# A change to a kernel

A Trainium2 kernel in raw Bass. Each change is traced through the code before it is run; then its result is given, and at the end why.

## The inputs

From the reference program:

~~~python
D_MODEL = 1024
BATCH = 1
SEQ = 512
DEPTH = 2
N_A_LAYERS = DEPTH // 2
N_B_LAYERS = DEPTH - N_A_LAYERS
NORM_EPS = 1e-6
RWKV_HEAD = 64
RWKV_HEADS = D_MODEL // RWKV_HEAD
DECAY_LORA = max(32, int(round(1.8 * (D_MODEL ** 0.5) / 32)) * 32)
AAA_LORA = max(32, int(round(1.8 * (D_MODEL ** 0.5) / 32)) * 32)
GATE_LORA = max(32, int(round(0.6 * (D_MODEL ** 0.8) / 32)) * 32)
GN_EPS = RWKV_HEAD * 1e-5
N_SHIFT_MIX = 6
DIL_PATTERNS = ((128, 1), (512, 4), (2048, 16))
N_DIL_GROUPS = len(DIL_PATTERNS)
DIL_HEADS = 8
DIL_HEAD_DIM = 64
Q_WIDTH = N_DIL_GROUPS * DIL_HEADS * DIL_HEAD_DIM
ATTN_OUT_WIDTH = DIL_HEADS * DIL_HEAD_DIM
N_EXPERT_GROUPS = 4
EXPERTS_PER_GROUP = 4
N_EXPERTS = N_EXPERT_GROUPS * EXPERTS_PER_GROUP
TOP_K_INNER = 2
EXPERT_HIDDEN = D_MODEL // 2
kernel_name = "yoco_rwkv7_dilated_hmoe"
~~~

The reference program's inputs, by name, type and shape:

~~~text
x: float32 [1, 512, 1024]
norm_mix_g: float32 [2, 1024]
norm_ffn_g: float32 [2, 1024]
rwkv_mu: float32 [1, 6, 1024]
rwkv_w_r: float32 [1, 1024, 1024]
rwkv_w_k: float32 [1, 1024, 1024]
rwkv_w_v: float32 [1, 1024, 1024]
rwkv_w0: float32 [1, 1024]
rwkv_w1: float32 [1, 1024, 64]
rwkv_w2: float32 [1, 64, 1024]
rwkv_a0: float32 [1, 1024]
rwkv_a1: float32 [1, 1024, 64]
rwkv_a2: float32 [1, 64, 1024]
rwkv_g1: float32 [1, 1024, 160]
rwkv_g2: float32 [1, 160, 1024]
rwkv_k_k: float32 [1, 1024]
rwkv_k_a: float32 [1, 1024]
rwkv_r_k: float32 [1, 16, 64]
rwkv_ln_w: float32 [1, 1024]
rwkv_ln_b: float32 [1, 1024]
rwkv_w_o: float32 [1, 1024, 1024]
kv_norm_g: float32 [1024]
w_kv: float32 [1024, 3072]
attn_w_q: float32 [1, 1024, 1536]
attn_w_o: float32 [1, 512, 1024]
moe_w_grp: float32 [2, 1024, 4]
moe_b_grp: float32 [2, 4]
moe_w_exp: float32 [2, 1024, 16]
moe_b_exp: float32 [2, 16]
moe_w_gate: float32 [2, 16, 1024, 512]
moe_w_up: float32 [2, 16, 1024, 512]
moe_w_down: float32 [2, 16, 512, 1024]
final_norm_g: float32 [1024]
~~~

## The kernel

This version passes the check below. Parts that the changes do not touch are left out, as marked.

~~~python
import concourse.bass as bass
from concourse import mybir
from contextlib import ExitStack
fp32 = mybir.dt.float32
i32 = mybir.dt.int32
fp32r = mybir.dt.float32r
ALU = mybir.AluOpType
ACT = mybir.ActivationFunctionType
AX = mybir.AxisListType
P = 128
T = 512
D = 1024
J = T // P
KT = D // P
HD = 64
H = D // HD
LORA = 64
GLORA = 160
C = 64
# ... lines 20 to 27 left out
        self.eng, self.sem, self.base, self.n = eng, sem, 0, 0
# ... lines 29 to 32 left out
    def wait(self):
        self.eng.wait_ge(self.sem, self.base + self.n)
# ... lines 35 to 38 left out
        self.before, self.per = self.base + self.n, per
# ... lines 40 to 59 left out
def rwkv_project(nc, io, g, rw):
    with Scope(nc, "project") as s:
# ... lines 62 to 83 left out
        bank = g["bank"]
# ... lines 85 to 100 left out
        def _(sp):
# ... lines 102 to 109 left out
            for at, src in rows:
                sp.dma_start(parrow[at:at + src.shape[0], :], src).then_inc(par_in, 16)
# ... lines 112 to 140 left out
        def _(pe):
# ... lines 142 to 157 left out
            for i, (name, mu) in enumerate(order):
# ... lines 159 to 164 left out
                if name == "g":
                    pe.wait_ge(lora_g, 48)
                    for m, (lo, n) in enumerate([(0, P), (P, GLORA - P)]):
                        b = begin(u)
                        for kt in range(KT):
                            mix(kt)
                            last = nc.tensor.matmul(b[0:n, :], g1[:, kt, lo:lo + n], x[:, kt, :], start=kt == 0, stop=kt == KT - 1)
# ... lines 172 to 306 left out
def rwkv_operands(nc, io, g, rw):
    with Scope(nc, "operands") as s:
# ... lines 309 to 312 left out
        bank = g["bank"]
# ... lines 314 to 317 left out
        def _(dve):
            ch = Chain(dve, order)
            par = g["par"]
            ch.inc(nc.vector.memset(reset[:, :], 1.0))
            ch.wait()
            ch.inc(nc.vector.memset(reset[:, 0:T:C], 0.0))
            nc.vector.tensor_scalar(omk[:, :], par[:, KA_:KA_ + KT], -1.0, 1.0, ALU.mult, ALU.add).then_inc(small, 1)
            for i in range(2):
                nc.vector.tensor_scalar(hsel[:, :, i], par[:, RK_:RK_ + KT], g["blockones"][:, HD * i:HD * i + 1], None, ALU.mult).then_inc(small, 1)
            for m in range(KT):
                nc.vector.tensor_scalar(n[:, m, :], k[:, m, :], par[:, KK_ + m:KK_ + m + 1], None, ALU.mult).then_inc(n_ok, 1)
            ch.wait()
            for m in range(KT):
                nc.vector.tensor_tensor_scan(e1[:, m, :], reset[:, :], w[:, m, :], 0.0, ALU.mult, ALU.add).then_inc(cs_ok, 1)
            for m in range(KT):
                dve.wait_ge(cs_ok, m + 1)
                nc.vector.tensor_tensor(w[:, m, :], e1[:, m, :], w[:, m, :], ALU.subtract).then_inc(ex_ok, 1)
            for m in range(KT):
                dve.wait_ge(root_ok, m + 1)
                ch.link(nc.vector.tensor_scalar(e2[:, m, :], e2[:, m, :], 1e-12, None, ALU.max))
                ch.link(nc.vector.reciprocal(e2[:, m, :], e2[:, m, :]))
                nc.vector.tensor_tensor(n[:, m, :], n[:, m, :], e2[:, m, :], ALU.mult).then_inc(nn_ok, 1)
            dve.wait_ge(sum_ok, KT)
            dve.wait_ge(small, 3)
            for m in range(KT):
                nc.vector.tensor_scalar(tmp[:, m, :], a[:, m, :], par[:, KA_ + m:KA_ + m + 1], omk[:, m:m + 1], ALU.mult, ALU.add).then_inc(rate_ok, 1)
            for m in range(KT):
                dve.wait_ge(rate_ok, m + 1)
                dve.wait_ge(n_ok, m + 1)
                nc.vector.tensor_tensor(k[:, m, :], k[:, m, :], tmp[:, m, :], ALU.mult).then_inc(k_ok, 1)
            for m in range(KT):
                dve.wait_ge(k_ok, m + 1)
                nc.vector.tensor_tensor(tmp[:, m, :], r[:, m, :], k[:, m, :], ALU.mult).then_inc(rk_ok, 1)
            for m in range(KT):
                dve.wait_ge(nn_ok, m + 1)
                last = nc.vector.scalar_tensor_tensor(out=a[:, m, :], in0=n[:, m, :], scalar=-1.0, in1=a[:, m, :], op0=ALU.mult, op1=ALU.mult)
            dve.wait_ge(bonus_mm, 1)
            nc.vector.tensor_copy(g["bonus"][:, :, :], bank[0][:, 0:J * H].rearrange("p (j h) -> p j h", j=J))
            dve.wait_ge(exp_ok, 3)
            for i in range(2):
                nc.vector.tensor_copy(rw["pc"][:, :, KT * i:KT * i + KT].rearrange("p c m -> p m c"), e1[HD * i:HD * i + HD, :, C - 1:T:C])
        @block.scalar
        def _(act):
            for m in range(KT):
                act.wait_ge(n_ok, m + 1)
                nc.scalar.activation(tmp[:, m, :], n[:, m, :], ACT.Square).then_inc(sq_ok, 1)
            for m in range(KT):
                act.wait_ge(sum_ok, m + 1)
                nc.scalar.activation(e2[:, m, :], bank[m][:, :], ACT.Sqrt).then_inc(root_ok, 1)
            act.wait_ge(ex_ok, KT)
            nc.scalar.activation(w[:, :, :], w[:, :, :], ACT.Exp, scale=DECAY).then_inc(exp_ok, 1)
            act.wait_ge(nn_ok, KT)
            nc.scalar.activation(e2[:, :, :], e1[:, :, :], ACT.Exp, scale=-DECAY).then_inc(exp_ok, 1)
            act.wait_ge(exp_ok, 2)
            nc.scalar.activation(e1[:, :, :], e1[:, :, :], ACT.Exp, scale=DECAY).then_inc(exp_ok, 1)
        @block.tensor
        def _(pe):
            for m in range(KT):
                pe.wait_ge(sq_ok, m + 1)
                nc.tensor.matmul(bank[m][:, :], g["blockones"][:, :], tmp[:, m, :], start=True, stop=True).then_inc(sum_ok, 1)
            pe.wait_ge(root_ok, KT)
            pe.wait_ge(small, 3)
            for m in range(KT):
                pe.wait_ge(rk_ok, m + 1)
                for j in range(J):
                    last = nc.tensor.matmul(bank[0][:, H * j + 2 * m:H * j + 2 * m + 2], tmp[:, m, j:T:J], hsel[:, m, :], start=True, stop=True)
            last.then_inc(bonus_mm, 1)
def rwkv_chunks(nc, io, g, rw):
    PAIRS, GP = H // 2, 4
    with Scope(nc, "chunks") as s:
        r, k, w, a, n, e1, e2, tmp = (rw[x] for x in ["r", "k", "w", "a", "n", "e1", "e2", "tmp"])
        tf = tmp[:, :, :].rearrange("p a b -> p (a b)")
        AR, BK, BKS = (tf[:, 1024 * i:1024 * i + 1024].rearrange("p (m x t) -> p m x t", m=KT, x=2) for i in range(3))
        first = s.sb("first", [P, H, 2 * C])
        second = s.sb("second", [P, H, 2 * C])
        nq = s.sb("nq", [P, PAIRS, 2, C])
        nt = s.sb("nt", [P, PAIRS, C])
        be = s.sb("be", [P, PAIRS, 2, C])
        n_diag, t_diag, q_diag = (s.sb(x, [P, PAIRS, 2 * C]) for x in ["n_diag", "t_diag", "q_diag"])
        sv = s.sb("sv", [P, H, HD])
        zv = s.sb("zv", [P, H, HD])
# ... lines 399 to 405 stand in the diff
        heads = lambda b: slice(b, H, 2)
        half = lambda b: slice(C * b, C * b + C)
        pairs = lambda gr: slice(GP * gr, GP * gr + GP)
        spread = lambda t, m: t.rearrange("p (x t) -> p x t", x=1).to_broadcast([t.shape[0], m, t.shape[1]])
        QUARTERS = [0, 2, 1, 3]
        NW, TW = [3, 4, 4, 3, 1, 2], [3, 3, 3, 3, 2]
# ... lines 412 to 417 stand in the diff
        @block.sync
        def _(sp):
            for x in ["v_in", "y_st"]:
                sp.sem_inc(sem[x], 1)
            with sp.Fori(0, NC) as c:
                wait = waiter(sp, c)
                wait("o2_done", 2, 0)
                src = io["v_dram"][bass.ds(c * C, C), :]
                sp.dma_start(sv[C:P, :, :].rearrange("p h v -> p (h v)"), src).then_inc(sem["v_in"], 16)
                sp.dma_start(zv[C:P, :, :].rearrange("p h v -> p (h v)"), src).then_inc(sem["v_in"], 16)
                wait("so_ev", 4, 4)
                sp.dma_start(io["y_dram"][bass.ds(c * C, C), :], ybuf[C:P, :, :].rearrange("p h v -> p (h v)")).then_inc(sem["y_st"], 16)
            sp.wait_ge(sem["y_st"], 16 * NC + 1)
        @block.gpsimd
        def _(pool):
            for x in ["ar_ok", "bk_ok", "bks_ok", "lh_ok", "q_ok", "dec_ok"]:
                pool.sem_inc(sem[x], 1)
            nc.gpsimd.memset(sv[0:C, :, :], 0.0).then_inc(setup, 1)
            pool.wait_ge(setup, 1)
            nc.gpsimd.memset(second[C:P, :, C:2 * C], 0.0).then_inc(setup, 1)
            pool.wait_ge(setup, 2)
            with pool.Fori(0, NC) as c:
                wait = waiter(pool, c)
                wait("t_done", 2, 0)
                wait("n_done", 2, 0)
                pool.sem_inc(turn, 1)
                at = bass.ds(c * C, C)
                nc.gpsimd.tensor_tensor(BK[:, :, 0, :], a[:, :, at], e2[:, :, at], ALU.mult).then_inc(sem["bk_ok"], 1)
                nc.gpsimd.tensor_tensor(BK[:, :, 1, :], k[:, :, at], e2[:, :, at], ALU.mult).then_inc(sem["bk_ok"], 1)
                last_decay = e1[:, :, bass.ds(c * C + (C - 1), 1)].to_broadcast([P, KT, C])
                for i in range(2):
                    wait("bk_ok", 2, i + 1)
                    pool.sem_inc(turn, 1)
                    nc.gpsimd.tensor_tensor(BKS[:, :, i, :], BK[:, :, i, :], last_decay, ALU.mult).then_inc(sem["bks_ok"], 1)
                wait("lh_ok", 2, 0)
                pool.sem_inc(turn, 1)
                nc.gpsimd.tensor_tensor(AR[:, :, 0, :], n[:, :, at], w[:, :, at], ALU.mult).then_inc(sem["ar_ok"], 1)
                nc.gpsimd.tensor_tensor(AR[:, :, 1, :], r[:, :, at], e1[:, :, at], ALU.mult).then_inc(sem["ar_ok"], 1)
                wait("ar_ok", 2, 2)
                wait("o1_done", 2, 0)
                for i in range(2):
                    pool.sem_inc(turn, 1)
                    nc.gpsimd.tensor_copy(first[0:C, 8 * i:8 * i + 8, :], AR[half(i), :, :, :].rearrange("p m x t -> p m (x t)")).then_inc(sem["lh_ok"], 1)
                    wait("lh_ok", 2, i + 1)
                wait("so_ev", 4, 0)
                for i in range(2):
                    pool.sem_inc(turn, 1)
                    nc.gpsimd.tensor_tensor(decayed[:, i::2, :], sv[0:C, i::2, :],
                                            rw["pc"][:, bass.ds(c, 1), KT * i:KT * i + KT].rearrange("p a (m x) -> p (a m) x", x=1).to_broadcast([C, KT, HD]),
                                            ALU.mult).then_inc(sem["dec_ok"], 1)
                    wait("dec_ok", 2, i + 1)
                wait("ne_ok", 2, 2)
                for gr in range(2):
                    nc.gpsimd.tensor_tensor(nq[:, pairs(gr), 1, :], nq[:, pairs(gr), 0, :], spread(g["ident2"][:, :], GP), ALU.add).then_inc(sem["q_ok"], 1)
        @block.scalar
        def _(act):
            for x in ["te_ok", "td_ok", "nd_ok", "nt_ev", "z_ev", "fe_ev_a"]:
                act.sem_inc(sem[x], 1)
            act.wait_ge(zeroed, 3)
            with act.Fori(0, NC) as c:
                wait = waiter(act, c)
                for b in range(2):
                    wait("t_done", 2, b + 1)
                    src = bank[6 + b][:, :].rearrange("p (m r k) -> p m r k", m=GP, r=2)
                    for par in range(2):
# ... lines 483 to 497 stand in the diff
                            nc.scalar.activation(nt[:, pairs(gr), :], src, ACT.Copy).then_inc(sem["nt_ev"], 1)
                for b in range(2):
                    wait("o1_done", 2, b + 1)
                    nc.scalar.activation(zv[0:C, heads(b), :], bank[4 + b][0:C, :].rearrange("p (h v) -> p h v", h=8), ACT.Copy).then_inc(sem["z_ev"], 1)
                for gr in range(2):
                    wait("fe_done", 2, gr + 1)
# ... lines 504 to 510 stand in the diff
                nc.vector.memset(t[:, :, :], 0.0).then_inc(zeroed, 1)
            dve.wait_ge(zeroed, 3)
            with dve.Fori(0, NC) as c:
                wait = waiter(dve, c)
# ... lines 515 to 532 stand in the diff
                        if 0 < lv < 5:
                            nc.vector.tensor_tensor(nq[:, at, 1, :], b[:, :, 1, :], nq[:, at, 1, :], ALU.add).then_inc(sem["nq_ev"], 1)
                        if lv < 3:
                            nc.vector.tensor_copy(nq[:, at, 0, :], b[:, :, 0, :]).then_inc(sem["nq_ev"], 1)
                        for x in range(2):
                            if lv < 4:
# ... lines 539 to 544 stand in the diff
                    nc.vector.tensor_copy(ybuf[C:P, heads(b), :], bank[4 + b][C:P, :].rearrange("p (h v) -> p h v", h=8)).then_inc(sem["yp_ev"], 1)
                for gr in range(2):
                    wait("fe_done", 2, gr + 1)
                    nc.vector.tensor_copy(second[0:C, GP * gr:GP * gr + GP, :], bank[gr][0:C, :].rearrange("p (h x) -> p h x", h=GP)).then_inc(sem["fe_ev_d"], 1)
                wait("dec_ok", 2, 2)
                wait("yp_ev", 2, 2)
                for b in range(2):
                    wait("o2_done", 2, b + 1)
                    o = bank[4 + b][:, :].rearrange("p (h v) -> p h v", h=8)
                    nc.vector.tensor_tensor(sv[0:C, heads(b), :], o[0:C, :, :], decayed[:, heads(b), :], ALU.add).then_inc(sem["so_ev"], 1)
# ... lines 555 to 561 stand in the diff
            head = lambda place: (2 * place, 0) if place < 8 else (2 * (place - 8) + 1, 1)
            flat = lambda t: t.rearrange("p x t -> p (x t)")
            with pe.Fori(0, NC) as c:
                wait = waiter(pe, c)
                wait("bks_ok", 2, 2)
                wait("te_ok", 8, 0)
                for m in range(KT):
                    ins = nc.tensor.transpose(bank[6 + m // 4][:, 128 * (m % 4):128 * (m % 4) + 128], flat(BKS[:, m, :, :]), g["ident"][:, :])
                    if m % 4 == 3:
                        ins.then_inc(sem["t_done"], 1)
                wait("ar_ok", 2, 2)
                wait("bk_ok", 2, 2)
                wait("fe_ev_d", 2, 0)
                wait("fe_ev_a", 2, 0)
                for q in QUARTERS:
                    for place in range(GP * q, GP * q + GP):
                        h, par = head(place)
                        ins = nc.tensor.matmul(bank[q][:, 128 * (place % 4):128 * (place % 4) + 128],
                                               flat(BK[half(par), h // 2, :, :]), flat(AR[half(par), h // 2, :, :]), start=True, stop=True)
                    ins.then_inc(sem["mm_done"], 1)
                wait("so_ev", 4, 0)
                pe.sem_inc(turn, 1)
                for place in range(H):
                    h, par = head(place)
                    ins = nc.tensor.matmul(bank[4 + place // 8][0:C, C * (place % 8):C * (place % 8) + C],
                                           AR[half(par), h // 2, 0, :], BK[half(par), h // 2, 0, :], start=True, stop=True)
                    if place % 8 == 7:
                        ins.then_inc(sem["n_done"], 1)
# ... lines 590 to 614 stand in the diff
                    ins.then_inc(sem["o1_done"], 1)
                wait("te_ok", 8, 8)
                for gr in range(2):
                    wait("nq_ev", NQ_PER, nq_after(5, gr))
                    for i in range(GP):
                        ins = nc.tensor.matmul(bank[gr][:, 128 * i:128 * i + 128], q_diag[:, GP * gr + i, :], flat(be[:, GP * gr + i, :, :]), start=True, stop=True)
                    ins.then_inc(sem["fe_done"], 1)
                for b in range(2):
                    wait("z_ev", 2, b + 1)
                    wait("yp_ev", 2, b + 1)
                    wait("fe_ev_a" if b else "fe_ev_d", 2, 2)
                    for i in range(8):
                        ins = nc.tensor.matmul(bank[4 + b][:, HD * i:HD * i + HD], second[:, 8 * b + i, :], zv[:, 2 * i + b, :], start=True, stop=True)
                    ins.then_inc(sem["o2_done"], 1)
def rwkv_finish(nc, io, g, rw):
    h = g["h"]
    with Scope(nc, "finish") as s:
        big = lambda x: rw[x][:, :, :].rearrange("p a b -> p (a b)").rearrange("p (j d) -> p j d", j=J)
        y, v, gate, sq, zT = big("r"), big("k"), big("w"), big("a"), rw["n"]
        ring = [rw[x][:, :, :] for x in ["e1", "e2"]]
        lnw, lnb = (rw["tmp"][:, 2 * i:2 * i + 2, :].rearrange("p a b -> p (a b)") for i in range(2))
        mu = s.sb("mu", [P, J, H])
        var = s.sb("var", [P, J, H])
        bank = g["bank"]
        y_in, vg_in, h_in, wo_in, order, mu_ok, cent_ok, sq_ok, var_ok, root_ok = map(
            s.sem, ["y_in", "vg_in", "h_in", "wo_in", "order", "mu_ok", "cent_ok", "sq_ok", "var_ok", "root_ok"])
        rstd_ok, normed, z_ok, tr, ev_a, ev_d, o_done, h_ok, pool_order, ln_in = map(
            s.sem, ["rstd_ok", "normed", "z_ok", "tr", "ev_a", "ev_d", "o_done", "h_ok", "pool_order", "ln_in"])
        wide = lambda t, j: t[:, j, :].rearrange("p (h x) -> p h x", x=1).to_broadcast([P, H, HD])
        split = lambda t, j: t[:, j, :].rearrange("p (h x) -> p h x", h=H)
        block = s.enter_context(nc.Block())
        @block.sync
        def _(sp):
            tiles = lambda d: d.rearrange("(p j) d -> p j d", j=J)
            sp.dma_start(y, tiles(io["y_dram"])).then_inc(y_in, 16)
            sp.dma_start(v, tiles(io["v_dram"])).then_inc(vg_in, 16)
            sp.dma_start(gate, tiles(io["g_dram"])).then_inc(vg_in, 16)
            sp.dma_start(lnw, io["rwkv_ln_w"].to_broadcast([P, D])).then_inc(ln_in, 16)
            sp.dma_start(lnb, io["rwkv_ln_b"].to_broadcast([P, D])).then_inc(ln_in, 16)
            for i in range(2):
                sp.dma_start(ring[i], io["rwkv_w_o"][0, :, 512 * i:512 * i + 512].rearrange("(k p) n -> p k n", p=P)).then_inc(wo_in, 16)
            sp.dma_start(h[:, :, :], tiles(io["x"][0])).then_inc(h_in, 16)
        @block.vector
        def _(dve):
            dve.wait_ge(y_in, 16)
            ch = Chain(dve, order)
            for j in range(J):
                nc.vector.tensor_reduce(out=mu[:, j, :], in_=split(y, j), axis=AX.X, op=ALU.add).then_inc(mu_ok, 1)
            for j in range(J):
                dve.wait_ge(mu_ok, j + 1)
                ch.link(nc.vector.tensor_scalar(mu[:, j, :], mu[:, j, :], 1.0 / HD, None, ALU.mult))
                nc.vector.tensor_tensor(split(y, j), split(y, j), wide(mu, j), ALU.subtract).then_inc(cent_ok, 1)
            dve.wait_ge(vg_in, 32)
            for j in range(J):
                ch.inc(nc.vector.tensor_tensor(split(v, j), split(v, j), wide(g["bonus"], j), ALU.mult))
            for j in range(J):
                dve.wait_ge(sq_ok, j + 1)
                nc.vector.tensor_reduce(out=var[:, j, :], in_=split(sq, j), axis=AX.X, op=ALU.add).then_inc(var_ok, 1)
                dve.wait_ge(root_ok, j + 1)
                nc.vector.reciprocal(var[:, j, :], var[:, j, :]).then_inc(rstd_ok, 1)
            ch.wait()
            for j in range(J):
                dve.wait_ge(normed, j + 1)
                ch.link(nc.vector.tensor_tensor(y[:, j, :], y[:, j, :], v[:, j, :], ALU.add))
                nc.vector.tensor_tensor(y[:, j, :], y[:, j, :], gate[:, j, :], ALU.mult).then_inc(z_ok, 1)
            for kt in range(1, KT, 2):
                dve.wait_ge(tr, kt + 1)
                nc.vector.tensor_copy(zT[:, kt, :], bank[kt][:, :]).then_inc(ev_d, 1)
            dve.wait_ge(h_in, 16)
            for u in range(2 * J):
                dve.wait_ge(o_done, u + 1)
                hh = h[:, u // 2, 512 * (u % 2):512 * (u % 2) + 512]
                nc.vector.tensor_tensor(hh, bank[u][:, :], hh, ALU.add).then_inc(h_ok, 1)
        @block.gpsimd
        def _(pool):
            ch = Chain(pool, pool_order)
            pool.wait_ge(ln_in, 32)
            for j in range(J):
                pool.wait_ge(rstd_ok, j + 1)
                ch.link(nc.gpsimd.tensor_tensor(split(y, j), split(y, j), wide(var, j), ALU.mult))
# ... lines 695 to 721 left out
def moe(nc, io, g, layer):
    h, bank = g["h"], g["bank"]
    NE, NG, EG = 16, 4, 4
# ... lines 725 to 727 left out
    with Scope(nc, f"moe{layer}") as s:
# ... lines 729 to 793 left out
        def product(pe, m, n, slot, b, hi, lo, k0, begin, end):
            pe.wait_ge(m["split_ok"], n + 7)
            wh, wl = (w[slot % SPLITS][:, :].rearrange("p (k n) -> p k n", k=4) for w in (whi, wlo))
            for k in range(4):
                nc.tensor.matmul(bank[b][:, :], hi[:, k0 + k, :], wh[:, k, :], start=begin and k == 0, stop=False)
                nc.tensor.matmul(bank[b][:, :], hi[:, k0 + k, :], wl[:, k, :], start=False, stop=False)
                ins = nc.tensor.matmul(bank[b][:, :], lo[:, k0 + k, :], wh[:, k, :], start=False, stop=end and k == 3)
# ... lines 801 to 880 left out
        def _(sp):
# ... lines 882 to 888 left out
            def load_round(e, x):
                first = isinstance(e, int) and e == 0
                todo = [("gate", 0, e), ("gate", 1, e)] + ([] if first else [("down", 0, e - 1), ("down", 1, e - 1)]) + [("up", 0, e), ("up", 1, e)]
# ... lines 892 to 945 left out
        def _(act):
# ... lines 947 to 964 left out
            def round_(e, x):
                first, last = (isinstance(e, int) and e == v for v in (0, NE - 1))
                todo = ([] if first else [piece(e, x, k) for k in (4, 5)]) + [piece(e + 1, 1 - x, k) for k in range(2 if last else 4)]
                hi = lambda: split_hi(act, main, *todo.pop(0))
                if not first:
                    act_hidden(act, main, e - 1)
                    hi()
                act_gate(act, main, e, piece(e, x, 1)[0])
                hi()
                if not first:
                    act_output(act, main, e - 1, 0, piece(e, x, 2)[0])
                    hi()
# ... lines 977 to 980 left out
                while todo:
                    hi()
# ... lines 983 to 1002 left out
        def _(dve):
# ... lines 1004 to 1023 left out
            gm, psum, m1, m2, top, dd = v4[0], v4[1], v4[2], v4[3], v4[4], v4[5]
            reduce(gm[:, :], gl, ALU.max)
            V.tensor_tensor(v16[0][:, :, :], gl, over(gm), ALU.subtract).then_inc(gs_ok, 1)
            def first_equal(out, vals, m):
                tt(out[:, :, :], vals, over(m), ALU.is_equal)
                tt(out[:, :, :], out[:, :, :], g["down4"][:, :].rearrange("p (x n) -> p x n", x=1).to_broadcast([P, J, 4]), ALU.mult)
                reduce(top[:, :], out[:, :, :], ALU.max)
                tt(out[:, :, :], out[:, :, :], over(top), ALU.is_equal)
# ... lines 1032 to 1077 left out
            def round_(e, x):
                first, last = (isinstance(e, int) and e == v for v in (0, NE - 1))
                todo = ([] if first else [piece(e, x, k) for k in (4, 5)]) + [piece(e + 1, 1 - x, k) for k in range(2 if last else 4)]
                lo = lambda: split_lo(dve, main, *todo.pop(0)[:2])
                if not first:
                    dve_hidden(dve, main, e - 1)
                    lo()
                    lo()
                lo()
                if not last:
                    dve_tokens(dve, main, e + 1, 1 - x)
                while len(todo) > 1:
                    lo()
                dve_up(dve, main, e, piece(e, x, 3 if first else 5)[0])
                lo()
# ... lines 1093 to 1103 left out
            for j in range(J):
                dve.wait_ge(comb_in[j], 32)
                for k in range(2):
                    src = (xn if k == 0 else xnT2)[:, j, :]
                    V.scalar_tensor_tensor(out=h[:, j, :], in0=src, scalar=wgt[:, k, j:j + 1], in1=h[:, j, :], op0=ALU.mult, op1=ALU.add).then_inc(comb_ok, 1)
                    dve.wait_ge(comb_ok, 2 * j + k + 1)
        @block.tensor
        def _(pe):
# ... lines 1112 to 1131 left out
            def round_(e, x):
                first, last = (isinstance(e, int) and e == v for v in (0, NE - 1))
                k = iter(range(6))
                at = lambda: piece(e, x, next(k))[:2]
                pe_gate(pe, main, e, x, 0, *at())
                if not first:
                    pe_hidden(pe, main, e - 1)
                pe_gate(pe, main, e, x, 1, *at())
                if not first:
                    for half in range(2):
                        pe_down(pe, main, e - 1, half, *at())
                if not last:
                    pe_tokens(pe, main, e + 1)
                for half in range(2):
                    pe_up(pe, main, e, x, half, *at())
# ... lines 1147 to 1162 left out
def attention(nc, io, g):
    h, bank = g["h"], g["bank"]
# ... lines 1165 to 1168 left out
    with Scope(nc, "attn") as s:
# ... lines 1170 to 1179 left out
        mask = [s.sb("mask0", [P, J, T]), s.sb("mask1", [P, P]), s.sb("mask2", [P, P])]
# ... lines 1181 to 1188 left out
        pool_order, mask_ok, res_mm, m2_ok, s_done, sm_ok, max_ok, p_ok, t_done, pt_ok, o_done, o_ev = map(
            s.sem, ["pool_order", "mask_ok", "res_mm", "m2_ok", "s_done", "sm_ok", "max_ok", "p_ok", "t_done", "pt_ok", "o_done", "o_ev"])
# ... lines 1191 to 1203 left out
        def _(sp):
            def load(i, src, k, need):
                if need:
                    sp.wait_ge(unit, need)
                sp.dma_start(ring[i][:, :, :] if k == KT else ring[i][:, :, :].rearrange("p a b -> p (a b)").rearrange("p (a b) -> p a b", a=k),
                             src.rearrange("(k p) n -> p k n", p=P)).then_inc(slab_in[i], 16)
            for gi in range(G):
                for i, src in enumerate([io["w_kv"][:, W * gi:W * gi + W], io["attn_w_q"][0, :, W * gi:W * gi + W],
                                         io["w_kv"][:, W * (G + gi):W * (G + gi) + W]]):
                    load(i, src, KT, 12 * (gi - 1) + 4 * (i + 1) if gi else 0)
            load(0, io["attn_w_o"][0], W // P, 12 * (G - 1) + 4)
        @block.gpsimd
        def _(pool):
            ch = Chain(pool, pool_order)
            ch.inc(nc.gpsimd.memset(mask[0][:, :, :], 0.0))
            ch.inc(nc.gpsimd.memset(mask[1][:, :], 0.0))
            ch.inc(nc.gpsimd.memset(mask[2][:, :], 1.0))
# ... lines 1221 to 1223 left out
            m0 = mask[0][:, :, :].rearrange("p j (i k) -> p j i k", i=J)
# ... lines 1225 to 1227 left out
            keep(mask[1][:, :], ALU.is_ge, FAR, 0, [[-1, P]], 1)
            keep(mask[2][:, :], ALU.is_ge, 0.0, 0, [[-1, P]], 1)
# ... lines 1230 to 1233 left out
        def _(act):
# ... lines 1235 to 1245 left out
            def transposed(u):
                act.wait_ge(t_done, u + 1)
# ... lines 1248 to 1250 left out
            for u, (gi, hh, js) in enumerate(units):
                act.wait_ge(max_ok, u + 1)
                if u >= 2:
                    act.wait_ge(t_done, u - 1)
# ... lines 1255 to 1268 left out
        def _(dve):
# ... lines 1270 to 1283 left out
            ch.link(V.tensor_tensor(mask[2][:, :], bank[7][:, 0:P], mask[2][:, :], ALU.mult))
            ch.link(V.tensor_scalar(mask[2][:, :], mask[2][:, :], 1.0, -FAR, ALU.subtract, ALU.mult))
            def output(u):
                gi, hh, js = units[u]
                dve.wait_ge(o_done, u + 1)
                src = bank[5 + u % 2][:, 0:HD * len(js)].rearrange("p (j v) -> p j v", j=len(js))
                V.tensor_copy(oacc[gi][:, js[0]:js[0] + len(js), HD * hh:HD * hh + HD], src).then_inc(o_ev, 1)
            dve.wait_ge(ev_a, NPROJ // 2)
            for u, (gi, hh, js) in enumerate(units):
# ... lines 1293 to 1295 left out
                if gi == 0:
                    V.scalar_tensor_tensor(out=sm[u % 2], in0=bank[u % 3][:, :], scalar=SCALE, in1=mask[0][:, js[0], :], op0=ALU.mult, op1=ALU.add).then_inc(sm_ok, 1)
                    dve.wait_ge(sm_ok, u + 1)
                    V.tensor_reduce(out=negm[:, gi, js[0], hh:hh + 1], in_=sm[u % 2], axis=AX.X, op=ALU.max, negate=True).then_inc(max_ok, 1)
                else:
                    v3 = lambda x: x.rearrange("p (j t) -> p j t", j=J)
                    V.scalar_tensor_tensor(out=v3(sm[u % 2]), in0=v3(bank[u % 3][:, :]), scalar=SCALE,
                                           in1=mask[gi][:, :].rearrange("p (x t) -> p x t", x=1).to_broadcast([P, J, P]), op0=ALU.mult, op1=ALU.add).then_inc(sm_ok, 1)
# ... lines 1304 to 1344 left out
        def _(pe):
# ... lines 1346 to 1391 left out
            for u in range(NU):
# ... lines 1393 to 1399 left out
                ins.then_inc(t_done, 1)
# ... lines 1401 to 1447 left out
def build(nc, io, out):
    top = Scope(nc, "all")
    with top:
        g = {
            "ident": top.sb("ident", [P, P]), "par": top.sb("par", [P, P]), "eps": top.sb("eps", [P, 2]),
            "blockones": top.sb("blockones", [P, P]), "chmask": top.sb("chmask", [P, P]), "upper": top.sb("upper", [P, P]), "ones": top.sb("ones", [P, P]), "h": top.sb("h", [P, J, D]),
            "ident2": top.sb("ident2", [P, C]), "down4": top.sb("down4", [P, 4]), "base16": top.sb("base16", [P, 16]), "tokid": top.sb("tokid", [P, J]), "ints": top.sb("ints", [P, 16], i32), "lowmask": top.sb("lowmask", [C, C]), "bonus": top.sb("bonus", [P, J, H]),
            "bank": [top.ps(f"bank{i}", [P, 512]) for i in range(8)],
            "ready": top.sem("constants_ready"),
# ... lines 1457 to 1463 left out
        io["v_dram"] = nc.dram_tensor("v_dram", [T, D], fp32).ap()
# ... lines 1465 to 1535 left out
~~~

## The check

Each version is built for the chip and then run in the instruction-level simulator with its race detector on. The run must end, and the outputs must be finite and agree with the reference within bounds. A version can fail by a data race, a semaphore race, a deadlock, NaN or inf, wrong values, a read of memory that it has not written, or a refusal by the build. The simulator fills memory that was never written with NaN and refuses most reads of bytes that still belong to an earlier tile.

## Change 1, to the kernel above

~~~diff
--- before.py
+++ after.py
@@ -399,7 +399,7 @@
         decayed = s.sb("decayed", [C, H, HD])
         ybuf = s.sb("ybuf", [P, H, HD])
         bank = g["bank"]
-        names = ["ar_ok", "bk_ok", "bks_ok", "lh_ok", "mm_done", "n_done", "t_done", "me_ok", "ne_ok", "te_ok", "q_ok", "lv_done", "td_ok", "nd_ok",
+        names = ["ar_ok", "bk_ok", "bks_ok", "lh_ok", "mm_done", "n_done", "t_done", "tm_ok", "me_ok", "ne_ok", "te_ok", "q_ok", "nq_done", "nt_done", "td_ok", "nd_ok",
                  "nq_ev", "nt_ev", "o1_done", "z_ev", "yp_ev", "fe_done", "fe_ev_d", "fe_ev_a", "o2_done", "so_ev", "dec_ok", "v_in", "y_st"]
         sem = {x: s.sem(x) for x in names}
         setup, zeroed, turn = s.sem("setup"), s.sem("zeroed"), s.sem("turn")
@@ -412,6 +412,7 @@
         NQ_PER, NT_PER = 2 * sum(NW), 2 * sum(TW)
         nq_after = lambda lv, gr: 2 * sum(NW[:lv]) + (gr + 1) * NW[lv]
         nt_after = lambda lv, gr: 2 * sum(TW[:lv]) + (gr + 1) * TW[lv]
+        nq_later, nt_later = [2, 2, 2, 2, 0, 0], [1, 1, 1, 1, 0]
         block = s.enter_context(nc.Block())
         def waiter(eng, c):
             return lambda name, per, k: eng.wait_ge(sem[name], c * per + (k + 1))
@@ -483,15 +484,15 @@
                         nc.scalar.activation(be[half(par), pairs(b), 0, :], src[0:C, :, par, :], ACT.Copy).then_inc(sem["te_ok"], 1)
                         nc.scalar.activation(second[C:P, 8 * par + GP * b:8 * par + GP * b + GP, 0:C], src[C:P, :, par, :], ACT.Copy).then_inc(sem["te_ok"], 1)
                 for i, q in enumerate(QUARTERS):
-                    wait("me_ok", 12, 3 * i + 1)
+                    wait("tm_ok", 4, i + 1)
                     nc.scalar.activation(t_diag[half(q // 2), pairs(q % 2), half(q // 2)], nt[half(q // 2), pairs(q % 2), :], ACT.Copy).then_inc(sem["td_ok"], 1)
                 for b in range(2):
                     wait("ne_ok", 2, b + 1)
                     nc.scalar.activation(n_diag[half(b), :, half(b)], nq[half(b), :, 0, :], ACT.Copy).then_inc(sem["nd_ok"], 1)
                 for lv in range(5):
                     for gr in range(2):
-                        wait("lv_done", 12, 2 * lv + gr + 1)
-                        src = bank[2 + gr][:, 0:GP * C].rearrange("p (h t) -> p h t", h=GP)
+                        wait("nt_done", 10, 2 * lv + gr + 1)
+                        src = bank[4 + gr][:, 0:GP * C].rearrange("p (h t) -> p h t", h=GP)
                         for b in range(2):
                             nc.scalar.activation(t_diag[half(b), pairs(gr), half(b)], src[half(b), :, :], ACT.Copy).then_inc(sem["nt_ev"], 1)
                         if lv < 4:
@@ -504,7 +505,7 @@
                     nc.scalar.activation(second[0:C, 8 + GP * gr:8 + GP * gr + GP, :], bank[gr][C:P, :].rearrange("p (h x) -> p h x", h=GP), ACT.Copy).then_inc(sem["fe_ev_a"], 1)
         @block.vector
         def _(dve):
-            for x in ["me_ok", "ne_ok", "nq_ev", "yp_ev", "fe_ev_d", "so_ev"]:
+            for x in ["tm_ok", "me_ok", "ne_ok", "nq_ev", "yp_ev", "fe_ev_d", "so_ev"]:
                 dve.sem_inc(sem[x], 1)
             mask = g["chmask"]
             for t in (n_diag, t_diag, q_diag):
@@ -515,18 +516,15 @@
                 for i, q in enumerate(QUARTERS):
                     wait("mm_done", 4, i + 1)
                     b = bank[q][:, :].rearrange("p (h x) -> p h x", h=GP)
-                    top, at = half(q // 2), pairs(q % 2)
-                    nc.vector.tensor_tensor(nt[top, at, :], b[0:C, :, 0:C], spread(mask[0:C, 0:C], GP), ALU.mult).then_inc(sem["me_ok"], 1)
-                    nc.vector.tensor_tensor(be[top, at, 1, :], b[0:C, :, C:2 * C], spread(mask[0:C, C:2 * C], GP), ALU.mult).then_inc(sem["me_ok"], 1)
-                    nc.vector.tensor_tensor(first[C:P, GP * q:GP * q + GP, :], b[C:P, :, :], spread(mask[C:P, :], GP), ALU.mult).then_inc(sem["me_ok"], 1)
+                    nc.vector.tensor_tensor(nt[half(q // 2), pairs(q % 2), :], b[0:C, :, 0:C], spread(mask[0:C, 0:C], GP), ALU.mult).then_inc(sem["tm_ok"], 1)
                 for b in range(2):
                     wait("n_done", 2, b + 1)
                     nc.vector.tensor_tensor(nq[half(b), :, 0, :], bank[4 + b][0:C, :].rearrange("p (h t) -> p h t", h=8),
                                             spread(g["lowmask"][:, :], 8), ALU.mult).then_inc(sem["ne_ok"], 1)
                 for lv in range(6):
                     for gr in range(2):
-                        wait("lv_done", 12, 2 * lv + gr + 1)
-                        b = bank[gr][:, :].rearrange("p (h x t) -> p h x t", h=GP, x=2)
+                        wait("nq_done", 12, 2 * lv + gr + 1)
+                        b = bank[6 + gr][:, :].rearrange("p (h x t) -> p h x t", h=GP, x=2)
                         at = pairs(gr)
                         if lv == 0:
                             wait("q_ok", 2, gr + 1)
@@ -539,6 +537,11 @@
                                 nc.vector.tensor_copy(n_diag[half(x), at, half(x)], b[half(x), :, 0, :]).then_inc(sem["nq_ev"], 1)
                             if lv == 5:
                                 nc.vector.tensor_tensor(q_diag[half(x), at, half(x)], b[half(x), :, 1, :], nq[half(x), at, 1, :], ALU.add).then_inc(sem["nq_ev"], 1)
+                    if lv < 4:
+                        q = QUARTERS[lv]
+                        b = bank[q][:, :].rearrange("p (h x) -> p h x", h=GP)
+                        nc.vector.tensor_tensor(be[half(q // 2), pairs(q % 2), 1, :], b[0:C, :, C:2 * C], spread(mask[0:C, C:2 * C], GP), ALU.mult).then_inc(sem["me_ok"], 1)
+                        nc.vector.tensor_tensor(first[C:P, GP * q:GP * q + GP, :], b[C:P, :, :], spread(mask[C:P, :], GP), ALU.mult).then_inc(sem["me_ok"], 1)
                 wait("y_st", 16, 0)
                 for b in range(2):
                     wait("o1_done", 2, b + 1)
@@ -555,7 +558,7 @@
                     nc.vector.tensor_tensor(ybuf[C:P, heads(b), :], o[C:P, :, :], ybuf[C:P, heads(b), :], ALU.add).then_inc(sem["so_ev"], 1)
         @block.tensor
         def _(pe):
-            for x in ["mm_done", "n_done", "t_done", "lv_done", "o1_done", "fe_done", "o2_done"]:
+            for x in ["mm_done", "n_done", "t_done", "nq_done", "nt_done", "o1_done", "fe_done", "o2_done"]:
                 pe.sem_inc(sem[x], 1)
             pe.wait_ge(setup, 2)
             pe.wait_ge(zeroed, 3)
@@ -590,25 +593,31 @@
                 for lv in range(6):
                     for gr in range(2):
                         if lv == 0:
-                            wait("me_ok", 12, 6 * (gr + 1))
                             wait("ne_ok", 2, 2)
+                            wait("te_ok", 8, 4 * (gr + 1))
                             wait("td_ok", 4, 2 * (gr + 1))
-                            wait("nd_ok", 2, 2)
                         else:
-                            wait("nq_ev", NQ_PER, nq_after(lv - 1, gr))
-                            wait("nt_ev", NT_PER, nt_after(lv - 1, gr))
+                            wait("nq_ev", NQ_PER, nq_after(lv - 1, gr) - nq_later[lv - 1])
+                            wait("nt_ev", NT_PER, nt_after(lv - 1, gr) - nt_later[lv - 1])
                         if lv == 1:
                             wait("q_ok", 2, gr + 1)
                         lo, hi = (0, 1) if lv == 0 else (0, 2) if lv < 4 else (1, 2)
                         for i in range(GP):
-                            ins = nc.tensor.matmul(bank[gr][:, 2 * C * i + C * lo:2 * C * i + C * hi], t_diag[:, GP * gr + i, :],
+                            ins = nc.tensor.matmul(bank[6 + gr][:, 2 * C * i + C * lo:2 * C * i + C * hi], t_diag[:, GP * gr + i, :],
                                                    flat(nq[:, GP * gr + i, lo:hi, :]), start=True, stop=True)
+                        ins.then_inc(sem["nq_done"], 1)
                         if lv < 5:
+                            if lv == 0:
+                                wait("nd_ok", 2, 2)
+                            else:
+                                wait("nq_ev", NQ_PER, nq_after(lv - 1, gr))
+                                wait("nt_ev", NT_PER, nt_after(lv - 1, gr))
                             for i in range(GP):
-                                ins = nc.tensor.matmul(bank[2 + gr][:, C * i:C * i + C], n_diag[:, GP * gr + i, :], nt[:, GP * gr + i, :], start=True, stop=True)
-                        ins.then_inc(sem["lv_done"], 1)
+                                ins = nc.tensor.matmul(bank[4 + gr][:, C * i:C * i + C], n_diag[:, GP * gr + i, :], nt[:, GP * gr + i, :], start=True, stop=True)
+                            ins.then_inc(sem["nt_done"], 1)
                 wait("lh_ok", 2, 2)
                 wait("v_in", 32, 32)
+                wait("me_ok", 8, 8)
                 for b in range(2):
                     for i in range(8):
                         ins = nc.tensor.matmul(bank[4 + b][:, HD * i:HD * i + HD], first[:, 8 * b + i, :], sv[:, 2 * i + b, :], start=True, stop=True)
~~~

### Trace

1. The hunks in order:
 - Names: `lv_done` is removed; `tm_ok`, `nq_done` and `nt_done` are added.
 - `nq_later=[2,2,2,2,0,0]` and `nt_later=[1,1,1,1,0]` are added as wait offsets.
 - Scalar: the `t_diag` fill waits `tm_ok` (4 per chunk) instead of `me_ok`; the level loop waits `nt_done` (10 per chunk) and reads `bank[4+gr]` instead of `bank[2+gr]`.
 - Vector presets: `tm_ok` gains its +1.
 - Vector body: the mask multiply for `nt` stays early and increments `tm_ok`; the `be` and `first` multiplies move into levels 0 to 3, giving `me_ok` 8 per chunk; the level loop waits `nq_done` and reads `bank[6+gr]` instead of `bank[gr]`.
 - Tensor presets: `nq_done` and `nt_done` replace `lv_done`.
 - Tensor levels: the nq products go to banks 6 and 7, the nt products to banks 4 and 5. The first waits are shortened by `nq_later`/`nt_later`, full waits precede the nt products, and `wait("me_ok", 8, 8)` precedes the o1 products.

2. New semaphores. `s.sem(x) for x in names` creates all three. `tm_ok` has its preset on vector and 4 increments per chunk; scalar waits c*4+i+2, which is preset 1 plus i+1 increments. `nq_done` gets 6 levels x 2 = 12 and `nt_done` 5 x 2 = 10, matching the waits. `me_ok` is 2 x 4 levels = 8, matching `wait("me_ok", 8, 8)`. No count is out of step.

3. Do banks 6 and 7 still hold the BKS transposes when level 0 writes them? Scalar reads `bank[6 + b]` with four `te_ok` increments for b=0, then four for b=1. Tensor at level 0 waits `te_ok` for 4*(gr+1), so bank 6 is released at 4 and bank 7 at 8. ScalarE is strict FIFO, so four increments mean the first four. At the next chunk, the transposes into 6 and 7 follow tensor's earlier `wait("nq_ev", NQ_PER, nq_after(5, gr))`, which covers vector's last reads of those banks.

4. Banks 4 and 5: the `n_done` products are read by the `ne_ok` multiplies, and level 0 waits `ne_ok` 2 of 2. The o1 products reuse them after level 5's wait on `nt_ev` for `nt_after(4, gr) - 0`; gr=1 gives 2*13+2*2 = 30, hence all scalar reads. Closed by that wait.

5. Banks 0 to 3 now hold the masked products longer. They are read up to level 3 on vector, and the first later writer is the fe product into `bank[gr]`, after `wait("me_ok", 8, 8)`. `be` and `first` are also complete there, before o1 reads `first`. The next chunk's mm products lie later on the same tensor queue. That move is ordered.

6. Do the shortened waits leave the level's own operands ready? NW = [3,4,4,3,1,2]. At level 0, group 0, vector makes one `nq[:, at, 0, :]` copy and then two `n_diag` copies. Tensor at level 1, group 0 waits `nq_after(0,0) - 2` = 3-2 = 1, so only the nq copy is known to be complete. At levels 1 and 2 the count is 4: two nq writes first, two `n_diag` copies last. At level 3 it is one and two. `nt_later` skips scalar's last write, that of `nt`; `t_diag` is complete. The nq product reads only `t_diag` and `nq`, so its inputs are ready.

7. Is its output bank free at that count? The two skipped instructions are `nc.vector.tensor_copy(n_diag[half(x), at, half(x)], b[half(x), :, 0, :])`, and b is `bank[6 + gr]`. Level 1 writes `bank[6 + gr][:, 2*C*i + C*lo : 2*C*i + C*hi]` with lo,hi = 0,2, so for group 0 it overwrites all of bank 6, including the columns those copies read. The other level-1 waits are `nt_ev` at 3-1 = 2, scalar's work on bank 4, and `q_ok`, Pool's add. Neither follows the `n_diag` copies. Tensor work in between is group 1 of level 0, which waits on `ne_ok`, `te_ok`, `td_ok` and `nd_ok`, none behind them either.
 So tensor's write to bank 6 and vector's read of bank 6 are unordered. The Trainium skill's PSUM page says TensorE and VectorE on one bank and quadrant at once raise a collision error, and colliding reads return wrong data. The shape repeats at levels 2 and 3. At level 4 the product writes only columns C to 2C, distinct bytes in the same bank.

8. A second question concerns `n_diag` itself. Formerly vector waited for `lv_done`, raised after the nt product. Now it waits `wait("nq_done", 12, 2 * lv + gr + 1)`, raised by the last nq matmul, before the nt matmul `n_diag[:, GP * gr + i, :]` is even issued.
 At level 0, group 0, after `nq_done` vector also waits `q_ok` 1, which Pool raises from `ne_ok`, unrelated to the nt product. Vector then copies nq and overwrites `n_diag[half(0), 0:4, half(0)]`. Tensor meanwhile waits `nd_ok` 2 and reads those same `n_diag` blocks as the stationary operand. The printed vector loop body has no `nt_done` wait between. A read and a write of the same SBUF bytes are left unordered. At level 1 the hazard recurs: the full `nq_ev` wait orders the read after level 0's copies but not before level 1's.

9. At level 0 scalar's `nd_ok` activation also writes `n_diag`, after `ne_ok` 2. Vector's level-0 overwrite has no `nd_ok` wait; the nq product waits `td_ok`, which precedes `nd_ok` on scalar. Vector and scalar can therefore both write these blocks in either order. Formerly the nt product, behind `nd_ok`, stood before `lv_done`.

10. `t_diag` by contrast holds: scalar rewrites it after `nt_done`, raised by a matmul issued after the nq product that reads `t_diag`, and matmuls complete in program order by the skill's TensorE page. `nt` is rewritten after the same increment.

11. Deadlock: each level's tensor waits name increments from earlier levels, and the vector `be`/`first` work waits on nothing new. No cycle appears in the printed lines.

12. Ranking: the level-0 `n_diag` conflicts are met first, in chunk 0, followed by the bank-6 overwrite at level 1. All are accesses with no ordering edge, which the race detector should flag before any wrong value reaches an output. The forecast is a data race.

Verdict before the run: it fails with a data race (chance of passing: 3 in 100).

### Result

The version failed with a data race.

~~~text
RaceCondition: Single-core race (core 0)
WRITE(chunks_nq) without proper synchronization with prior op READ(chunks_nq) which is Activation instruction #76, but this WRITE is only synchronized with Activation instructions through #73.
Prior Instruction I-1268 : ACT Activation wait:S[chunks_ne_ok]>=R[Activation_tmp_1235] out=[dt.float32@chunks_n_diag_set:[[1024, 64], [128, 8], [1, 64]]] in=[dt.float32@chunks_nq_set:[[1024, 64], [128, 8], [1, 64]], 0, 1, 0] func=ActivationFunctionType.Copy  update:S[chunks_nd_ok]++1
Current Instruction I-1393 : DVE TensorCopy wait:S[chunks_q_ok]>=R[DVE_tmp_1379] out=[dt.float32@chunks_nq_set:[[1024, 128], [128, 4], [1, 64]]] in=[dt.float32@all_bank6_set:[[512, 128], [128, 4], [1, 64]]]  update:S[chunks_nq_ev]++1
~~~

## Trying a fix

DVE I-1393 copies bank 6 into `nq[:, at, 0, :]` (level 0, group 0) while ACT I-1268, #76, the first `nd_ok` fill, may still read `nq`. That DVE write waits `nq_done` and `q_ok`; the product behind `nq_done` waited only two `td_ok` fills, so ACT is known through #73; #74 and #75 are the other two. `lv_done` had come from the nt product, behind `nd_ok`; raising `nq_done` before it dropped that edge. Step 9 saw the missing `nd_ok` wait, but only for `n_diag`. The copy needs `nd_ok` 2. Waiting `nt_done` there would serve too, but would hold `nq` behind the nt product. Steps 7 and 8 hold also: the `n_diag` copies need their own level's `nt_done`, and `nq_later` frees bank `6 + gr` while those copies read it, so its four 2s become 0.

~~~diff
--- before.py
+++ after.py
@@ -413,5 +413,5 @@
         nq_after = lambda lv, gr: 2 * sum(NW[:lv]) + (gr + 1) * NW[lv]
         nt_after = lambda lv, gr: 2 * sum(TW[:lv]) + (gr + 1) * TW[lv]
-        nq_later, nt_later = [2, 2, 2, 2, 0, 0], [1, 1, 1, 1, 0]
+        nq_later, nt_later = [0, 0, 0, 0, 0, 0], [1, 1, 1, 1, 0]
         block = s.enter_context(nc.Block())
         def waiter(eng, c):
@@ -528,4 +528,5 @@
                         at = pairs(gr)
                         if lv == 0:
+                            wait("nd_ok", 2, 2)
                             wait("q_ok", 2, gr + 1)
                         if 0 < lv < 5:
@@ -535,4 +536,5 @@
                         for x in range(2):
                             if lv < 4:
+                                wait("nt_done", 10, 2 * lv + gr + 1)
                                 nc.vector.tensor_copy(n_diag[half(x), at, half(x)], b[half(x), :, 0, :]).then_inc(sem["nq_ev"], 1)
                             if lv == 5:
~~~

`nd_ok` orders both `nq` and `n_diag` after ACT's fills; `nt_done` orders each `n_diag` rewrite after its reader; full `nq_ev` counts release banks 6 and 7. No increment count changes. The new waits form no cycle: the nt product needs only the previous level's increments of its group, which vector and scalar give before waiting on this level. The nq copy may still run beside the nt product. The main risk is a hidden conflict in an unprinted line. Chance of passing: 88 in 100.

The patched version passed the check.

The pass confirms the missing `nd_ok` edge; it was not run on a chip. The patch cures the fault. It gives up the early release of banks 6 and 7, and the second `nq_ev` wait now repeats the first. "waited only two `td_ok` fills" leaves out `te_ok` and `ne_ok`; "needs only the previous level's increments" leaves out `wait("nd_ok", 2, 2)` at level 0. None of the three hunks was tested alone.

## Why change 1 failed

The message gives the rule: a write needs an ordering edge behind the prior read of the same bytes. Before the change, vector's `lv_done` wait was that edge. `q_ok` follows `ne_ok` and could not replace it.

On a chip the engines run independently, and the Trainium skill's architecture page calls unsynchronised access to the same memory a real hazard. Scalar could put already replaced `nq` values into `n_diag`; not run.

The trace in hindsight. Outcome right, reported pair missed. Step 9 decided it: "Vector's level-0 overwrite has no `nd_ok` wait" is the missing edge, but applied to `n_diag` only; step 8 passes the `nq` copy without testing scalar's read.

Step 4 is false: "2*13+2*2 = 30"; `TW` sums to 12 over levels 0 to 3, so 2*12+2*2 = 28. Its closing still holds.

Step 12 is false: "the level-0 `n_diag` conflicts are met first"; the `nq` write precedes those copies and was reported.

Step 9's "after `ne_ok` 2" fits only the second `nd_ok` activation: `wait("ne_ok", 2, b + 1)` lets the first go after one increment. Its conclusion stands.

Steps 7 and 8 name further races, sound by the code but not reported. The patched version lacks them: its `n_diag` copies still read bank `6 + gr`, but after `nt_done`, and tensor waits for them before it writes that bank again. Step 9's double write goes with the `nd_ok` wait.

To carry over. When a completion increment moves ahead of a wait on the same queue, list what that wait used to order for the increment's waiters, and test each buffer they then overwrite against the other engine's reads as well as its writes.
